# A change to a kernel

A Trainium2 kernel in raw Bass. Each change is traced through the code before it is run; then its result is given, and at the end why.

## The inputs

From the reference program:

~~~python
D_MODEL = 1024
BATCH = 1
SEQ = 1024
DEPTH = 1
DEC_BATCH = 8
DEC_SEQ = 4
PAST_LEN = 4096
PAGE_SIZE = 128
N_META = 16
MIX_WIDTH = D_MODEL
GLA_HEADS = 4
GLA_DV = MIX_WIDTH // 2 // GLA_HEADS
GLA_DK = GLA_DV // 2
GLA_GATE_RANK = 16
GLA_TAU = 16.0
GLA_CHUNK = 64
MLA_HEADS = 8
MLA_DV = MIX_WIDTH // 2 // MLA_HEADS
MLA_NOPE = 64
MLA_ROPE = 32
MLA_Q_LORA = 384
MLA_KV_LORA = 256
MLA_SCALE = (MLA_NOPE + MLA_ROPE) ** -0.5
ROPE_BASE = 10000.0
Q_BLOCK = 128
D_FF = 2816
CONV_W = 3
DN_ALPHA = (2.0 * DEPTH) ** 0.25
DN_BETA = (8.0 * DEPTH) ** -0.25
NORM_EPS = 1e-5
NEG_INF = -1e30
IN_SIZES = (GLA_HEADS * GLA_DK, GLA_HEADS * GLA_DK, GLA_HEADS * GLA_DV, GLA_HEADS * GLA_DV,
            GLA_GATE_RANK, MLA_Q_LORA, MLA_KV_LORA, MLA_ROPE)
IN_OFFSETS = tuple(int(o) for o in np.cumsum(IN_SIZES)[:-1])
IN_COLS = int(sum(IN_SIZES))
V_START = 2 * GLA_HEADS * GLA_DK
V_END = V_START + GLA_HEADS * GLA_DV
kernel_name = 'hymba_gla_mla_deepnorm_step'
~~~

The reference program's inputs, by name, type and shape:

~~~text
x_prompt: float32 [1, 1024, 1024]
x_sample: float32 [8, 4, 1024]
cache_ckv: float32 [320, 128, 256]
cache_krope: float32 [320, 128, 32]
page_table: int32 [8, 32]
state_gla: float32 [8, 4, 64, 128]
state_conv: float32 [8, 2, 2816]
meta_tokens: float32 [16, 1024]
ln_emb_g: float32 [1024]
ln_emb_b: float32 [1024]
w_in: float32 [1024, 2224]
w_gate_up: float32 [16, 256]
b_gate: float32 [256]
gla_norm_g: float32 [128]
mla_q_norm_g: float32 [384]
mla_kv_norm_g: float32 [256]
w_uq: float32 [384, 768]
w_uk: float32 [256, 512]
w_uv: float32 [256, 512]
w_o: float32 [1024, 1024]
ln1_g: float32 [1024]
ln1_b: float32 [1024]
w_ffn_in: float32 [1024, 5632]
conv_w: float32 [3, 2816]
conv_b: float32 [2816]
w_down: float32 [2816, 1024]
ln2_g: float32 [1024]
ln2_b: float32 [1024]
~~~

## The kernel

This version passes the check below. Parts that the changes do not touch are left out, as marked.

~~~python
from contextlib import ExitStack
import numpy as np
import concourse.bass as bass
from concourse import mybir
ALU = mybir.AluOpType
ACT = mybir.ActivationFunctionType
AX = mybir.AxisListType
F32 = mybir.dt.float32
F32R = mybir.dt.float32r
I32 = mybir.dt.int32
P = 128
D = 1024
# ... lines 13 to 31 left out
FC = DFF // P
# ... lines 33 to 80 left out
def build(nc, ins, outs):
    with ExitStack() as ctx:
# ... lines 83 to 251 left out
        def norm_rstd(j, n):
            r = stat[0:n, 16 * j + 14:16 * j + 15]
            pool_settle(nc.gpsimd.tensor_scalar(r, stat[0:n, 16 * j + 13:16 * j + 14], EPS, None, ALU.add))
            return nc.gpsimd.tensor_tensor(r, r, mhalf[0:n, 0:1], ALU.pow)
        def norm_apply(j, n, x, g=lng, b=lnb):
            dve_settle(nc.vector.scalar_tensor_tensor(out=x, in0=x, scalar=stat[0:n, 16 * j + 12:16 * j + 13],
                                                      in1=g[0:n, :], op0=ALU.subtract, op1=ALU.mult))
            return nc.vector.scalar_tensor_tensor(out=x, in0=x, scalar=stat[0:n, 16 * j + 14:16 * j + 15],
                                                  in1=b[0:n, :], op0=ALU.mult, op1=ALU.add)
        def dve_ab(dve):
# ... lines 262 to 290 left out
            dve_settle(nc.vector.tensor_scalar(first_row[:, :], ps[:, 1, P:P + 2 * DEC_B], lane[:, 0:1], None, add))
            nc.vector.tensor_copy(rope_at[:, :], first_row[:, :])
            for s in range(4):
                last = nc.vector.tensor_scalar(row_at[:, :, s], first_row[:, :], 4.0, float(s), mult, add)
# ... lines 295 to 307 left out
            nc.vector.tensor_tensor(x2, krt[:, 2, :, :], krt[:, 3, :, :], ALU.add)
# ... lines 309 to 322 left out
        def cumulate(dve, m):
# ... lines 324 to 328 left out
            dve_settle(nc.vector.tensor_tensor_scan(t_x[:, m, :], scanm[:, :], t_b[:, m, :], 0.0, ALU.mult, ALU.add))
# ... lines 330 to 358 left out
        def pool_ab(pool):
# ... lines 360 to 373 left out
            for j, n in enumerate((QL, KVL)):
                last = nc.gpsimd.tensor_scalar(mrow[:, :, 2 + j], mrow[:, :, j], 1.0 / n, EPS, ALU.mult, ALU.add)
# ... lines 376 to 612 left out
        mult, add, sub = ALU.mult, ALU.add, ALU.subtract
# ... lines 614 to 772 left out
        def dve_c(dve):
# ... lines 774 to 795 left out
            def states(i):
                for c in range(2):
# ... lines 798 to 801 left out
                    for m in range(2):
                        last = nc.vector.scalar_tensor_tensor(
                            out=sst[(n + 1) % 4][:, m, :], in0=sst[n % 4][:, m, :], scalar=ebl[:, m, 9 + n:10 + n],
                            in1=ps[:, 2 + c, P * m:P * m + P], op0=mult, op1=add)
# ... lines 806 to 829 left out
            for m in range(2):
                dve.wait_ge(u_done, m + 1)
                for b in range(DEC_B):
                    nc.vector.scalar_tensor_tensor(
                        out=s_in[:, m, b, :], in0=s_in[:, m, b, :], scalar=ebl[:, m, b:b + 1],
                        in1=ps[:, U_BANKS[m][b // 4], GV * (b % 4):GV * (b % 4) + GV], op0=mult, op1=add)
# ... lines 836 to 846 left out
        def pool_c(pool):
            for i in range(NT):
                r = rows(i)
                pool.wait_ge(osum_ready, i + 1)
                pool_settle(nc.gpsimd.tensor_scalar(orow[0:r, i % 2, 4:8], orow[0:r, i % 2, 0:4], 1.0 / GV, EPS, mult, add))
# ... lines 852 to 1024 left out
        def dve_prep(dve):
# ... lines 1026 to 1033 left out
            for g, key in enumerate(prep):
# ... lines 1035 to 1055 left out
                elif kind == "qr":
# ... lines 1057 to 1067 left out
                    nc.vector.tensor_tensor(qrot[i % 2][0:r, :, 0:16], rtmp[0:r, 0, :, :], rtmp[0:r, 1, :, :], sub)
                    last = nc.vector.tensor_tensor(qrot[i % 2][0:r, :, 16:32], rtmp[0:r, 2, :, :], rtmp[0:r, 3, :, :], add)
# ... lines 1070 to 1224 left out
        def dve_d(dve):
            dve_prep(dve)
            def maxes(k):
# ... lines 1228 to 1234 left out
                if what == "tail":
                    x, t = s[:, POS_T:SEQ], ps[:, 6 + k, X_TAIL:X_TAIL + N_META]
                    c = wide[:, SEQ:SEQ + 32]
                    last = dve_settle(nc.vector.tensor_tensor(x, x, c[:, 0:SEQ - POS_T], add))
                    nc.vector.tensor_tensor_reduce(out=s[:, 0:n], in0=s[:, 0:n], in1=wide[:, 0:1].broadcast_to((P, n)),
                                                   scale=-MLA_SCALE, scalar=-NEG, op0=add, op1=ALU.min, accum_out=m[:, 0:1])
                    dve_settle(nc.vector.tensor_tensor_reduce(out=t, in0=t, in1=c[:, SEQ - POS_T:32], scale=-MLA_SCALE, scalar=-NEG,
                                                              op0=add, op1=ALU.min, accum_out=m[:, 1:2]))
                    last = nc.vector.tensor_tensor(m[:, 2:3], m[:, 0:1], m[:, 1:2], ALU.min)
                else:
                    last = nc.vector.tensor_tensor_reduce(out=s[:, 0:n], in0=s[:, 0:n], in1=wide[:, SEQ - n:SEQ], scale=-MLA_SCALE,
                                                          scalar=-NEG, op0=add, op1=ALU.min, accum_out=m[:, 2:3])
# ... lines 1247 to 1258 left out
            def row_sums(j):
# ... lines 1260 to 1263 left out
                if what == "tail":
                    dve_settle(nc.vector.tensor_tensor(rsum[:, k, 0:1], rsum[:, k, 0:1], rsum[:, k, 1:2], add))
# ... lines 1266 to 1559 left out
        def wo_low_part(dve, n):
            k = W_ORDER[n]
            dve.wait_ge(wo_high, n + 1)
            nc.vector.tensor_tensor(wo_lo[:, k, :], wo_raw[:, k, :], wo_hi(k).bitcast(F32), sub).then_inc(wo_split, 1)
# ... lines 1564 to 1572 left out
        def dve_e(dve):
            dve.wait_ge(o_out, N_JOBS)
            dve.wait_ge(latent_stored, 96)
            def maxes(k):
# ... lines 1577 to 1581 left out
                if s is None:
                    dve_settle(nc.vector.tensor_tensor(x, x, consts[:, C_SN + NS * g:C_SN + NS * g + NS], add))
# ... lines 1584 to 1596 left out
            def accumulate(k):
# ... lines 1598 to 1603 left out
                else:
                    last = nc.vector.scalar_tensor_tensor(out=l, in0=sst_m[:, k - 1, M_L:M_L + 1], scalar=a,
                                                          in1=sst_m[:, k, M_SUM:M_SUM + 1], op0=mult, op1=add)
# ... lines 1607 to 1611 left out
                else:
                    last = nc.vector.scalar_tensor_tensor(out=o, in0=o, scalar=a, in1=ps[:, 7, 0:KVL], op0=mult, op1=add)
# ... lines 1614 to 1648 left out
        h1_ready = sem("h1_ready")
# ... lines 1650 to 1694 left out
        def cat_lo(dve, i):
            c = fcol(i)
            dve.wait_ge(cat_high, i + 1)
            nc.vector.tensor_tensor(cs_lo[i % 2][:, :, :], catT[:, :, c:c + P], cs_hi[i % 2][:, :, :].bitcast(F32),
                                    sub).then_inc(cat_split, 1)
# ... lines 1700 to 1719 left out
        def dve_f(dve):
            for j in range(4, KC):
                wo_low_part(dve, j)
            def h1_lo(i):
                for h in range(2):
                    dve.wait_ge(h1_high, 2 * i + h + 1)
                    for c, a, b in up_spans(i):
                        last = nc.vector.tensor_tensor(h1T_lo[:, 4 * h:4 * h + 4, c:c + b - a],
                                                       ps[:, 4 + h, :].rearrange("p (k t) -> p k t", k=4)[:, :, a:b],
                                                       h1T_hi[:, 4 * h:4 * h + 4, c:c + b - a].bitcast(F32), sub)
                    last.then_inc(h1_split, 1)
            def tile_sum(i):
# ... lines 1732 to 1736 left out
                dve_settle(nc.vector.scalar_tensor_tensor(out=x, in0=x, scalar=ALPHA,
                                                          in1=ps[0:r, b:b + 2, :].rearrange("p b c -> p (b c)"),
                                                          op0=mult, op1=add))
# ... lines 1740 to 1796 left out
                pe.wait_ge(cat_split, NT)
                for n in range(KC):
                    for h in range(2):
                        last = mix_part(i, n, h)
                        if n == KC - 1:
                            last.then_inc(mix_done, 1)
                    if n in (1, 3, 5):
                        last.then_inc(wo_read, 1)
            first_mix()
            turn_latents(pe)
            for i in range(1, NT - 1):
                mix(i)
                turn(i - 1)
            last_mix()
            turn(NT - 2)
            up_part(pe, 0, 1, 0)
            up_part(pe, 0, 1, 1)
            pe.wait_ge(h1_split, 2 * (NT - 1))
            up_part(pe, 0, 2, 0)
            turn(NT - 1)
            up_part(pe, 0, 2, 1)
        def pool_f(pool):
            for i in range(NT):
                r = frows(i)
                x = hr[i % 2][0:r, :]
                pool.wait_ge(stats_done, NT + i + 1)
                norm_rstd(i, r).then_inc(rstd_done, 1)
                pool.wait_ge(h1_ready, i + 1)
                pool.dma_start(h1_res[fcol(i):fcol(i) + r, :], x).then_inc(h1_stored[i % 2], 16)
        f_raw = [at(f"f_raw{i}", [P, 4, 2, P], E0 + 4096 * i) for i in range(2)]
        f_hi = [at(f"f_hi{i}", [P, 4, 2, P], E0 + 8192 + 8192 * i, F32R) for i in range(2)]
        f_lo = [at(f"f_lo{i}", [P, 4, 2, P], E0 + 12288 + 8192 * i, F32R) for i in range(2)]
        a11, a21 = f_raw[0][:, :, 0, :], f_raw[0][:, :, 1, :]
        a12, a22 = f_raw[1][:, :, 0, :], f_raw[1][:, :, 1, :]
        s_sum = [at(f"s_sum{i}", [P, 4, P], E0 + 113312 + 2048 * i)[:, :, :] for i in range(4)]
        op_hi = [at(f"op_hi{q}", [P, 4, P], E0 + 8192 + 4096 * q, F32R) for q in range(7)]
        op_lo = [at(f"op_lo{q}", [P, 4, P], E0 + 10240 + 4096 * q, F32R) for q in range(7)]
        t_hi = [at(f"t_hi{j}", [P, 4, HALF], E0 + 36864 + 8480 * j, F32R) for j in range(4)]
        t_lo = [at(f"t_lo{j}", [P, 4, HALF], E0 + 70784 + 8480 * j, F32R) for j in range(4)]
        t_sum = [at(f"t_sum{j}", [P, 4, HALF], E0 + 70784 + 8480 * j) for j in range(4)]
        b_raw = {(0, 0): at("b_raw00", [P, 4, HALF], E0 + 36864), (0, 1): at("b_raw01", [P, 4, HALF], E0 + 36864 + 16960),
                 (1, 1): t_sum[2], (1, 0): t_sum[3]}
        EXT = DEC_B * (DEC_T + 2)
        ext = at("ext", [P, EXT + 2 + SEQ], E0 + 104704)
        LC = EXT + SEQ
        conv = at("conv", [P, LC], E0 + 109024)
        old_rows = at("old_rows", [2 * DEC_B, DFF], E0 + 70784)
        oldT = at("oldT", [P, FC, DEC_B, 2], 2496)
        newT = at("newT", [P, FC, 18], E0 + 196544)
        gap_hi = at("gap_hi", [P, 4, T], E0 + 127936)
        gap_lo = at("gap_lo", [P, 4, T], E0 + 162240)
        GAP = slice(FIRST_UP + HALF, T)
        u2, u3, p1 = gap_hi[:, 0, GAP], gap_hi[:, 1, GAP], gap_hi[:, 2, GAP]
        gst = gap_lo[:, 0:2, FIRST_UP + HALF:FIRST_UP + HALF + (NS + SEQ) // 2]
        up = gap_lo[:, 2:4, GAP]
        g_res = nc.dram_tensor("g_res", (FC, P, NS + SEQ), F32, kind="Internal").ap()
        old_loaded = sem("old_loaded")
        old_turned = sem("old_turned")
        old_out = sem("old_out")
        f_loaded = [sem(f"f_loaded{i}") for i in range(2)]
        f_used = sem("f_used")
        a_mm = sem("a_mm")
        t_dve = sem("t_dve")
        t_pool = sem("t_pool")
        t_high = sem("t_high")
        t_split = sem("t_split")
        s_done = sem("s_done")
        op_high = sem("op_high")
        op_split = sem("op_split")
        prod_done = sem("prod_done")
        x_out = sem("x_out")
        acc_out = sem("acc_out")
        conv_act = sem("conv_act")
        conv_dve = sem("conv_dve")
        ext_old = sem("ext_old")
        g_done = sem("g_done")
        g_stored = sem("g_stored")
        new_kept = sem("new_kept")
        B_OF = ((0, 0), 1, 0, 2, (1, 0), (1, 1), 3)
        T_READY = (None, 2, 2, 4, None, None, 4)
        ACC = (0, 2, 4, 2, 0, 4, 2)
        FIRST_IN = (True, True, True, False, False, False, False)
        OP_OF = (a11, s_sum[1], s_sum[0], s_sum[2], a12, s_sum[3], a22)
        S_OF = (0, 2, 2, 3, 0, 4, 0)
        def product_count(c, q):
            return 7 * c - 5 + q
        def split_count(c, q):
            return 7 * c - 4 + q
        U2, U3, C22, C12, C21 = range(5)
        def p1_count(c):
            return 2 * c
        def ext_count(c):
            return 2 * c + 1
        def acc_count(c, what):
            return 5 * c - 2 + what
        def quarter(x, j, n):
            c = FIRST_UP + HALF * n
            return x[:, 4 * j:4 * j + 4, c:c + HALF]
        def b_part(q, x_hi, x_lo, k, c, n):
            o = B_OF[q]
            if isinstance(o, int):
                return [x[o][:, k, c:c + n] for x in (t_hi, t_lo)]
            j, half = o
            c += FIRST_UP + HALF * half
            return [x[:, 4 * j + k, c:c + n] for x in (x_hi, x_lo)]
        def load_unit(sp, c, h):
            w = ins["w_ffn_in"].rearrange("(k p) (u f) -> p k u f", p=P, u=2)
            for u in range(2):
                sp.dma_start(f_raw[h][:, :, u, :], w[:, 4 * h:4 * h + 4, u, bass.ds(c * P, P)]).then_inc(f_loaded[h], 16)
        def store_gated(sp, c):
            sp.wait_ge(g_done, c + 1)
            sp.dma_start(g_res[bass.ds(c, 1), :, :].rearrange("a p (b t) -> p (a b) t", b=2), gst).then_inc(g_stored, 16)
        def sp_g(sp):
            sp.wait_ge(cat_split, NT)
            sp.dma_start(old_rows[:, :], ins["state_conv"].rearrange("b j f -> (b j) f")).then_inc(old_loaded, 16)
            sp.wait_ge(wo_read, 1)
            load_unit(sp, 0, 0)
            load_unit(sp, 0, 1)
            for h in range(2):
                sp.wait_ge(op_split, h + 1)
                load_unit(sp, 1, h)
            with sp.Fori(1, FC - 1) as c:
                sp.wait_ge(s_done, 4 * c)
                sp.wait_ge(op_split, split_count(c, 0))
                load_unit(sp, c + 1, 0)
                sp.wait_ge(op_split, split_count(c, 6))
                load_unit(sp, c + 1, 1)
                store_gated(sp, c - 1)
            sp.wait_ge(h1_turned, 2 * NT)
            for m in range(2):
                load_d(sp, m)
            store_gated(sp, FC - 2)
        def up_part(pe, u, b, h):
            if u == 0 and b == 1:
                pe.wait_ge(op_split, h + 1)
            c0, n = UP[b]
            for k in range(4):
                last = mm3(ps[:, 3 * u + b, 0:n], [x[h][:, k, u, :] for x in (f_hi, f_lo)],
                           [x[:, 4 * h + k, c0:c0 + n] for x in (h1T_hi, h1T_lo)],
                           h == 0 and k == 0, h == 1 and k == 3)
            return last
        def pe_g(pe):
            for j in range(6):
                if j == 0:
                    pe.wait_ge(old_loaded, 16)
                    pe.wait_ge(stats_done, 2 * NT)
                for c in range(4 * j, min(4 * j + 4, FC)):
                    last = nc.tensor.transpose(ps[:, 6 + j // 3, 64 * (j % 3) + 16 * (c % 4):64 * (j % 3) + 16 * (c % 4) + 16],
                                               old_rows[:, P * c:P * c + P], ident[0:16, 0:16])
            last.then_inc(old_turned, 1)
            def product(c, q):
                pe.wait_ge(op_split, split_count(c, q))
                if T_READY[q]:
                    pe.wait_ge(t_split, T_READY[q])
                if q == 0:
                    pe.wait_ge(x_out, ext_count(c - 1))
                elif q == 1:
                    pe.wait_ge(acc_out, acc_count(c - 1, C21))
                elif q == 3:
                    pe.wait_ge(acc_out, acc_count(c, U2))
                elif q == 4:
                    pe.wait_ge(x_out, p1_count(c))
                elif q == 5:
                    pe.wait_ge(acc_out, acc_count(c, C22))
                for s, (c0, n) in enumerate(SUB):
                    for k in range(4):
                        (ah, al), (bh, bl) = (op_hi[q][:, k, :], op_lo[q][:, k, :]), b_part(q, h1T_hi, h1T_lo, k, c0, n)
# ... lines 1964 to 1980 left out
        def high(act, c, h):
            act.wait_ge(f_loaded[h], 32 * c + 32)
            nc.scalar.activation(f_hi[h][:, :, :, :], f_raw[h][:, :, :, :], ACT.Copy).then_inc(op_high, 1)
        def op_high_part(act, c, q):
            if q in (0, 4, 6):
                act.wait_ge(f_loaded[0 if q == 0 else 1], 32 * c + 32)
            else:
                act.wait_ge(s_done, 4 * c - 4 + S_OF[q])
# ... lines 1989 to 1992 left out
        def tap(act, c):
            act.wait_ge(x_out, ext_count(c))
            if not (isinstance(c, int) and c == 0):
# ... lines 1996 to 1999 left out
        def act_g(act):
# ... lines 2001 to 2012 left out
            op_high_part(act, 1, 0)
            op_high_part(act, 1, 1)
            act.wait_ge(a_mm, 1)
            nc.scalar.activation(ext[:, 0:EXT].rearrange("p (b j) -> p b j", b=DEC_B)[:, :, 2:],
                                 ps[:, 0, 0:NS].rearrange("p (b t) -> p b t", b=DEC_B), ACT.Copy)
            nc.scalar.activation(ext[:, EXT:EXT + 320], ps[:, 0, 34:354], ACT.Copy)
            nc.scalar.activation(ext[:, EXT + 320:EXT + 674], ps[:, 1, 0:354], ACT.Copy)
            nc.scalar.activation(ext[:, EXT + 674:EXT + 1026], ps[:, 2, 0:352], ACT.Copy).then_inc(x_out, 1)
            act.wait_ge(t_pool, 3)
            t_high_part(3)
            act.wait_ge(t_pool, 4)
            t_high_part(2)
            act.wait_ge(prod_done, 1)
            for q in range(2, 6):
                op_high_part(act, 1, q)
            tap(act, 0)
            def body(c, more):
                act.wait_ge(prod_done, product_count(c - 1, 6))
                op_high_part(act, c, 6)
                act.wait_ge(prod_done, product_count(c, 0))
                act.wait_ge(acc_out, acc_count(c - 1, C21))
                for s, (c0, n) in enumerate(SUB):
                    last = nc.scalar.activation(p1[:, c0:c0 + n], ps[:, s, 0:n], ACT.Copy)
                last.then_inc(x_out, 1)
                if more:
                    op_high_part(act, c + 1, 0)
                silu(act, c - 1)
                if more:
                    for q in range(1, 4):
                        act.wait_ge(prod_done, product_count(c, q))
                        op_high_part(act, c + 1, q)
                else:
                    act.wait_ge(op_split, split_count(c, 6))
                    step_high(act, 0)
                act.wait_ge(prod_done, product_count(c, 4))
                act.wait_ge(new_kept, c)
                nc.scalar.activation(ext[:, 0:EXT].rearrange("p (b j) -> p b j", b=DEC_B)[:, :, 2:],
                                     ps[:, 0, 0:NS].rearrange("p (b t) -> p b t", b=DEC_B), ACT.Copy)
                nc.scalar.activation(ext[:, EXT:EXT + 232], ps[:, 0, 34:266], ACT.Copy)
                nc.scalar.activation(ext[:, EXT + 232:EXT + 496], ps[:, 1, 0:264], ACT.Copy).then_inc(x_out, 1)
                if more:
                    op_high_part(act, c + 1, 4)
                    act.wait_ge(prod_done, product_count(c, 5))
                    op_high_part(act, c + 1, 5)
                else:
                    step_high(act, 1)
                act.wait_ge(g_done, c)
                tap(act, c)
            with act.Fori(1, FC - 1) as c:
                body(c, True)
            body(FC - 1, False)
        def low(dve, c, h):
            dve.wait_ge(op_high, 2 * c + (h + 1))
            nc.vector.tensor_tensor(f_lo[h][:, :, :, :], f_raw[h][:, :, :, :], f_hi[h][:, :, :, :].bitcast(F32),
                                    sub).then_inc(op_split, 1)
        def op_low_part(dve, c, q):
            dve.wait_ge(op_high, split_count(c, q))
            nc.vector.tensor_tensor(op_lo[q][:, :, :], OP_OF[q], op_hi[q][:, :, :].bitcast(F32), sub).then_inc(op_split, 1)
        def raw_block(eng, ops, j, n):
            eng.wait_ge(h1_split, 2 * (NT - n))
            ops.tensor_tensor(b_raw[j, n][:, :, :], quarter(h1T_hi, j, n).bitcast(F32), quarter(h1T_lo, j, n).bitcast(F32),
                              add).then_inc(t_pool if j else t_dve, 1)
        def late_tap(dve, c, j):
            if j:
                dve.wait_ge(conv_act, 2 * c + 1)
            else:
                dve.wait_ge(conv_dve, 2 * c + 1)
            nc.vector.scalar_tensor_tensor(out=conv[:, :], in0=ext[:, j:j + LC],
                                           scalar=vcol[:, bass.ds(c + V_ROWS["conv_w"] + j * FC, 1)],
                                           in1=conv[:, :], op0=mult, op1=add).then_inc(conv_dve, 1)
        def gated_up(dve, c):
            dve.wait_ge(conv_act, 2 * c + 2)
            dve.wait_ge(acc_out, acc_count(c, C21))
            if not (isinstance(c, int) and c == 0):
                dve.wait_ge(g_stored, 16 * c)
            n = (NS + SEQ) // 2
            nc.vector.tensor_tensor(gst[:, 0, 0:NS].rearrange("p (b t) -> p b t", b=DEC_B),
                                    conv[:, 0:EXT].rearrange("p (b j) -> p b j", b=DEC_B)[:, :, 0:DEC_T],
                                    up[:, 0, 0:NS].rearrange("p (b t) -> p b t", b=DEC_B), mult)
            m = HALF - NS - N_META_UP
# ... lines 2093 to 2098 stand in the diff
                dve.wait_ge(t_high, n)
                nc.vector.tensor_tensor(t_lo[j][:, :, :], t_sum[j][:, :, :], t_hi[j][:, :, :].bitcast(F32),
                                        sub).then_inc(t_split, 1)
            raw_block(dve, nc.vector, 0, 0)
            dve.wait_ge(old_turned, 1)
            dve.wait_ge(t_dve, 2)
            nc.vector.tensor_tensor(t_sum[0][:, :, :], b_raw[0, 1][:, :, :], b_raw[0, 0][:, :, :], sub).then_inc(t_dve, 1)
            dve.wait_ge(t_dve, 3)
            dve.wait_ge(t_pool, 1)
            nc.vector.tensor_tensor(t_sum[1][:, :, :], b_raw[1, 1][:, :, :], t_sum[0][:, :, :], sub).then_inc(t_dve, 1)
            dve.wait_ge(t_dve, 4)
            t_low_part(0, 1)
            op_low_part(dve, 1, 0)
            op_low_part(dve, 1, 1)
            dve.wait_ge(t_pool, 3)
            t_low_part(1, 2)
            dve.wait_ge(prod_done, 1)
            nc.vector.tensor_copy(up[:, 0, 0:354], ps[:, 3, 0:354]).then_inc(acc_out, 1)
            nc.vector.tensor_copy(up[:, 0, 354:HALF], ps[:, 4, 0:HALF - 354])
            nc.vector.tensor_copy(up[:, 1, 0:708 - HALF], ps[:, 4, HALF - 354:354])
            nc.vector.tensor_copy(up[:, 1, 708 - HALF:HALF], ps[:, 5, 0:352]).then_inc(acc_out, 1)
            t_low_part(3, 3)
            op_low_part(dve, 1, 2)
            t_low_part(2, 4)
            for q in range(3, 6):
                op_low_part(dve, 1, q)
            def body(c, more):
                late_tap(dve, c - 1, 1)
                op_low_part(dve, c, 6)
                if more:
                    op_low_part(dve, c + 1, 0)
                late_tap(dve, c - 1, 0)
                dve.wait_ge(prod_done, product_count(c, 1))
                dve.wait_ge(x_out, p1_count(c))
# ... lines 2133 to 2138 stand in the diff
                    last = nc.vector.tensor_tensor(u3[:, c0:c0 + n], ps[:, 2 + s, 0:n], p1[:, c0:c0 + n], add)
                last.then_inc(acc_out, 1)
                dve.wait_ge(acc_out, acc_count(c, U3))
                for s, (c0, n) in enumerate(SUB):
                    last = nc.vector.tensor_tensor(up[:, 1, c0:c0 + n], ps[:, 4 + s, 0:n], u3[:, c0:c0 + n], add)
                last.then_inc(acc_out, 1)
                if more:
                    for q in range(1, 5):
                        op_low_part(dve, c + 1, q)
                else:
                    step_low(dve, 0)
                dve.wait_ge(prod_done, product_count(c, 5))
                dve.wait_ge(acc_out, acc_count(c, U2))
                dve.wait_ge(new_kept, c)
                for s, (c0, n) in enumerate(SUB):
                    e = EXT + 496 + c0
                    last = nc.vector.tensor_tensor(ext[:, e:e + n], ps[:, 4 + s, 0:n], u2[:, c0:c0 + n], add)
                last.then_inc(acc_out, 1)
                if more:
                    op_low_part(dve, c + 1, 5)
                else:
                    step_low(dve, 1)
                dve.wait_ge(prod_done, product_count(c, 6))
                for s, (c0, n) in enumerate(SUB):
                    last = nc.vector.tensor_tensor(up[:, 0, c0:c0 + n], ps[:, 2 + s, 0:n], p1[:, c0:c0 + n], add)
                last.then_inc(acc_out, 1)
            with dve.Fori(1, FC - 1) as c:
                body(c, True)
# ... lines 2167 to 2186 stand in the diff
            pool.wait_ge(mix_done, 2 * NT)
            raw_block(pool, nc.gpsimd, 1, 0)
# ... lines 2189 to 2202 stand in the diff
                pool.wait_ge(x_out, ext_count(c))
                if not (isinstance(c, int) and c == 0):
                    pool.wait_ge(acc_out, acc_count(c, C12))
# ... lines 2206 to 2222 stand in the diff
        RAW, SPL = 4, 3
        d_raw = [at(f"d_raw{i}", [P, D], o) for i, o in enumerate((6400, 10496, E0 + 8192, E0 + 12288))]
        d_hi = [at(f"d_hi{i}", [P, D], o, F32R) for i, o in enumerate((E0, E0 + 113312, E0 + 24576))]
        d_lo = [at(f"d_lo{i}", [P, D], o, F32R) for i, o in enumerate((E0 + 4096, E0 + 117408, E0 + 28672))]
        g_raw = [at(f"g_raw{i}", [P, 3 * P], E0 + 121600 + 1536 * i) for i in range(RAW)]
        g_dec = at("g_dec", [P, FC, NS], E0 + 41472)
        g_hi = [at(f"g_hi{i}", [P, 3 * P], o, F32R) for i, o in enumerate((512, E0 + 16384, E0 + 19456))]
        g_lo = [at(f"g_lo{i}", [P, 3 * P], o, F32R) for i, o in enumerate((4864, E0 + 17920, E0 + 20992))]
        yd = at("yd", [NS, D], E0 + 36864)
        y = [at(f"y{i}", [P, D], E0 + 152512 + 4096 * i) for i in range(6)]
        new_rows = at("new_rows", [18, DFF], E0 + 177088)
        ln2g = at("ln2g", [P, D], E0 + 188352)
        ln2b = at("ln2b", [P, D], E0 + 192448)
        d_loaded = [sem(f"d_loaded{i}") for i in range(RAW)]
        g_dec_loaded = sem("g_dec_loaded")
        y_loaded = [sem(f"y_loaded{i}") for i in range(4)]
        d_high = sem("d_high")
        d_split = sem("d_split")
        d_used = sem("d_used")
        tile_done = sem("tile_done")
        y_summed = sem("y_summed")
        y_ready = sem("y_ready")
        y_stored = [sem(f"y_stored{i}") for i in range(3)]
        new_turned = sem("new_turned")
        new_out = sem("new_out")
        h_steps = [(g, k) for g in range(3) for k in range(FC)]
        h_tiles = [1, 2, 3, 0, 4, 5, 6, 7, 8]
        FIRST_SUM = (0, 3, 7)
        NK = len(h_steps)
        PIECE_AT = tuple(2 + (3 * i) // 2 for i in range(12))
        centered = {}
        def yrows(i):
            return NS if i == 0 else P
        def load_d(sp, m):
            g, k = h_steps[m]
            c, n = step_cols(g)
            sp.dma_start(d_raw[m % RAW][:, :], ins["w_down"][P * k:P * k + P, :]).then_inc(d_loaded[m % RAW], 16)
            if g == 0:
                sp.wait_ge(g_stored, 16 * (k + 1))
            sp.dma_start(g_raw[m % RAW][:, 0:n], g_res[k, :, c:c + n]).then_inc(d_loaded[m % RAW], 16)
        def step_cols(g):
            return NS + P * (H_GROUPS[g][0] - 1), P * len(H_GROUPS[g])
        def step_high(act, m):
            g, k = h_steps[m]
            act.wait_ge(d_loaded[m % RAW], 32 * (m // RAW + 1))
            n = step_cols(g)[1]
            nc.scalar.activation(g_hi[m % SPL][:, 0:n], g_raw[m % RAW][:, 0:n], ACT.Copy)
            nc.scalar.activation(d_hi[m % SPL][:, :], d_raw[m % RAW][:, :], ACT.Copy).then_inc(d_high, 1)
        def step_low(dve, m):
            g, k = h_steps[m]
            dve.wait_ge(d_high, m + 1)
            n = step_cols(g)[1]
            nc.vector.tensor_tensor(g_lo[m % SPL][:, 0:n], g_raw[m % RAW][:, 0:n], g_hi[m % SPL][:, 0:n].bitcast(F32), sub)
            nc.vector.tensor_tensor(d_lo[m % SPL][:, :], d_raw[m % RAW][:, :], d_hi[m % SPL][:, :].bitcast(F32),
                                    sub).then_inc(d_split, 1)
        Y_LOAD_AT = {(0, 4): 0, (0, 6): 1, (0, 8): 2, (1, 4): 3, (1, 6): 4, (1, 8): 5, (1, 12): 6, (2, 4): 7, (2, 6): 8}
        def sp_h(sp):
            sp.wait_ge(prod_done, product_count(FC - 1, 1))
            load_d(sp, 2)
            load_d(sp, 3)
            sp.wait_ge(prod_done, product_count(FC - 1, 6))
            for i in range(2):
                sp.wait_ge(h1_stored[i], 16 * (5 - i))
            for t, name in ((ln2g, "ln2_g"), (ln2b, "ln2_b")):
                sp.dma_start(t[:, :], ins[name].rearrange("(a d) -> a d", a=1).broadcast_to((P, D))).then_inc(gain_loaded, 16)
            for m in range(RAW, NK):
                if h_steps[m - RAW][0] == 1:
                    sp.wait_ge(d_used, m - RAW + 1)
                else:
                    sp.wait_ge(d_split, m - RAW + 1)
                if m == RAW + 2:
                    store_gated(sp, FC - 1)
                load_d(sp, m)
                if h_steps[m] == (0, FC - 1):
                    sp.dma_start(g_dec[:, :, :], g_res[:, :, 0:NS].rearrange("k p t -> p k t")).then_inc(g_dec_loaded, 16)
                if h_steps[m] == (0, 8):
                    sp.wait_ge(g_stored, 16 * FC)
                if h_steps[m] in Y_LOAD_AT:
                    j = Y_LOAD_AT[h_steps[m]]
                    i = h_tiles[j]
# ... lines 2303 to 2330 left out
        def dve_h(dve):
            def load_wait(j):
                dve.wait_ge(y_loaded[j % 4], 16 * (j // 4 + 1))
            def tile_sum(j, bank, c0=0, n=D):
                x = y[j % 6][:, c0:c0 + n]
                return nc.vector.scalar_tensor_tensor(out=x, in0=x, scalar=ALPHA,
                                                      in1=ps[:, bank:bank + 2, :].rearrange("p b c -> p (b c)")[:, c0:c0 + n],
                                                      op0=mult, op1=add)
            def decode_sum(j):
# ... lines 2340 to 2343 left out
                return nc.vector.scalar_tensor_tensor(out=x, in0=x, scalar=ALPHA, in1=yd[:, :], op0=mult, op1=add)
# ... lines 2345 to 2359 left out
            def tile_center(j):
# ... lines 2361 to 2365 left out
                nc.vector.scalar_tensor_tensor(out=x, in0=x, scalar=stat[0:r, 16 * j + 12:16 * j + 13],
                                               in1=ln2g[0:r, :], op0=sub, op1=mult).then_inc(dve_step, 1)
            def tile_scale(j):
# ... lines 2369 to 2372 left out
                nc.vector.scalar_tensor_tensor(out=x, in0=x, scalar=stat[0:r, 16 * j + 14:16 * j + 15],
                                               in1=ln2b[0:r, :], op0=mult, op1=add).then_inc(y_ready, 1)
# ... lines 2375 to 2566 left out
~~~

## The check

Each version is built for the chip and then run in the instruction-level simulator with its race detector on. The run must end, and the outputs must be finite and agree with the reference within bounds. A version can fail by a data race, a semaphore race, a deadlock, NaN or inf, wrong values, a read of memory that it has not written, or a refusal by the build. The simulator fills memory that was never written with NaN and refuses most reads of bytes that still belong to an earlier tile.

## Change 1, to the kernel above

~~~diff
--- before.py
+++ after.py
@@ -2093,6 +2093,19 @@
             nc.vector.tensor_tensor(gst[:, 0, NS:NS + m], conv[:, EXT:EXT + m], up[:, 0, NS + N_META_UP:HALF], mult)
             nc.vector.tensor_tensor(gst[:, 0, NS + m:n], conv[:, EXT + m:EXT + n - NS], up[:, 1, 0:n - NS - m], mult)
             nc.vector.tensor_tensor(gst[:, 1, :], conv[:, EXT + n - NS:LC], up[:, 1, n - NS - m:HALF], mult).then_inc(g_done, 1)
+        def s_part(ops, i):
+            out, x, y, op = ((s_sum[0], a21, a22, add), (s_sum[1], s_sum[0], a11, sub),
+                             (s_sum[2], a11, a21, sub), (s_sum[3], a12, s_sum[1], sub))[i]
+            ops.tensor_tensor(out, x, y, op).then_inc(s_done, 1)
+        def sums(dve, c):
+            for h in range(2):
+                dve.wait_ge(f_loaded[h], 32 * c + 32)
+            s_part(nc.vector, 0)
+            dve.wait_ge(s_done, 4 * c - 3)
+            s_part(nc.vector, 1)
+            s_part(nc.vector, 2)
+            dve.wait_ge(s_done, 4 * c - 2)
+            s_part(nc.vector, 3)
         def dve_g(dve):
             dve.wait_ge(h1_turned, 2 * NT)
             def t_low_part(j, n):
@@ -2133,6 +2146,8 @@
                 for s, (c0, n) in enumerate(SUB):
                     last = nc.vector.tensor_tensor(u2[:, c0:c0 + n], ps[:, 2 + s, 0:n], p1[:, c0:c0 + n], add)
                 last.then_inc(acc_out, 1)
+                if more:
+                    sums(dve, c + 1)
                 gated_up(dve, c - 1)
                 dve.wait_ge(prod_done, product_count(c, 3))
                 for s, (c0, n) in enumerate(SUB):
@@ -2167,20 +2182,6 @@
             body(FC - 1, False)
             late_tap(dve, FC - 1, 1)
             late_tap(dve, FC - 1, 0)
-        def sums(pool, c, n):
-            for i in n:
-                if i == 0:
-                    if not (isinstance(c, int) and c == 1):
-                        pool.wait_ge(op_split, split_count(c - 1, 5))
-                    for h in range(2):
-                        pool.wait_ge(f_loaded[h], 32 * c + 32)
-                out, x, y, op = ((s_sum[0], a21, a22, add), (s_sum[1], s_sum[0], a11, sub),
-                                 (s_sum[2], a11, a21, sub), (s_sum[3], a12, s_sum[1], sub))[i]
-                if i == 1:
-                    pool.wait_ge(s_done, 4 * c - 3)
-                if i == 3:
-                    pool.wait_ge(s_done, 4 * c - 2)
-                nc.gpsimd.tensor_tensor(out, x, y, op).then_inc(s_done, 1)
         def pool_g(pool):
             e = ext[:, 0:EXT].rearrange("p (b j) -> p b j", b=DEC_B)
             raw_block(pool, nc.gpsimd, 1, 1)
@@ -2189,14 +2190,20 @@
             for i in range(2):
                 pool.wait_ge(h1_stored[i], 16 * (5 - i))
             pool.wait_ge(h1_turned, 2 * NT)
-            sums(pool, 1, (0, 1))
+            for h in range(2):
+                pool.wait_ge(f_loaded[h], 64)
+            s_part(nc.gpsimd, 0)
+            pool.wait_ge(s_done, 1)
+            s_part(nc.gpsimd, 1)
             pool.wait_ge(t_dve, 4)
             pool.wait_ge(t_pool, 2)
             nc.gpsimd.tensor_tensor(t_sum[3][:, :, :], b_raw[1, 0][:, :, :], t_sum[1][:, :, :], sub).then_inc(t_pool, 1)
             pool.wait_ge(t_dve, 2)
             pool.wait_ge(t_pool, 1)
             nc.gpsimd.tensor_tensor(t_sum[2][:, :, :], b_raw[1, 1][:, :, :], b_raw[0, 1][:, :, :], sub).then_inc(t_pool, 1)
-            sums(pool, 1, (2, 3))
+            s_part(nc.gpsimd, 2)
+            pool.wait_ge(s_done, 2)
+            s_part(nc.gpsimd, 3)
             pool.wait_ge(old_out, 1)
             nc.gpsimd.tensor_copy(e[:, :, 0:2], oldT[:, 0, :, :]).then_inc(ext_old, 1)
             def keep(c):
@@ -2206,17 +2213,15 @@
                 nc.gpsimd.tensor_copy(newT[:, bass.ds(c, 1), 0:16].rearrange("p a (b j) -> p (a b) j", b=DEC_B), e[:, :, 4:6])
                 nc.gpsimd.tensor_copy(newT[:, bass.ds(c, 1), 16:18].rearrange("p a j -> p (a j)"),
                                       ext[:, EXT + SEQ:EXT + SEQ + 2]).then_inc(new_kept, 1)
-            def body(c, more):
+            def body(c):
                 pool.wait_ge(conv_dve, 2 * c)
                 nc.gpsimd.tensor_copy(e[:, :, 0:2], oldT[:, bass.ds(c, 1), :, :].rearrange("p a b j -> p (a b) j")
                                       ).then_inc(ext_old, 1)
-                if more:
-                    sums(pool, c + 1, range(4))
                 keep(c)
             keep(0)
             with pool.Fori(1, FC - 1) as c:
-                body(c, True)
-            body(FC - 1, False)
+                body(c)
+            body(FC - 1)
         H_GROUPS = ((1, 2, 3), (4, 5, 6), (7, 8))
         PAIRS = ((3, 0, 1), (2, 3, 0), (1, 2))
         DEC_BANK, TURN_BANK = 2, 3
~~~

### Trace

1. The hunks, in order.
 - Hunk 1 adds `s_part(ops, i)` and `sums(dve, c)`: f_raw (a11, a21, a12, a22), s_sum[0..3], s_done, f_loaded.
 - Hunk 2 calls `sums(dve, c + 1)` in the vector body, after the u2 writes and before `gated_up`.
 - Hunk 3 deletes the pool `sums`, with its waits on op_split (`split_count(c - 1, 5)`), f_loaded and s_done.
 - Hunk 4 writes the c = 1 sums inline on pool.
 - Hunk 5 takes `sums` out of the pool body, leaving the `oldT` copy and `keep(c)`.

2. Counts for c = 1 on pool. Before, part 0 waited on f_loaded[h] >= 32*1+32 = 64; now 64. Part 1 waited s_done >= 4*1-3 = 1; now 1. Part 3 waited s_done >= 4*1-2 = 2; now 2. The order 0, 1, t_sum[3], t_sum[2], 2, 3 is unchanged. The new code equals the old for c = 1, so this hunk closes.

3. Operands on the vector engine. `s_part(nc.vector, i)` takes `s_sum` views [P,4,P] F32 and a11 = `f_raw[0][:, :, 0, :]`, [P,4,P] with a step of 2P; all are SBUF, 128 partitions starting at 0, F32. A tensor_tensor with two SBUF inputs in the same quadrant is legal by the Trainium skill's VectorE page. `add` and `sub` are bound in the enclosing scope at `mult, add, sub = ALU.mult, ALU.add, ALU.subtract`, before `sums` is called. Legal.

4. Is a RAW across s_sum guarded? In `sums(dve, c)`, s_sum[1] = s_sum[0] - a11 waits s_done >= 4c-3. After the four sums for c-1, s_done = 4(c-1) = 4c-4; part 0 makes 4c-3. For c = 2: 5, from 4. Part 3 reads s_sum[1], waits 4c-2 = 6, which is parts 0 and 1. Could part 2 meet the 4c-2 in place of part 1? Parts 0, 1 and 2 are all on one in-order queue, and the old code had the same three on pool. The VectorE queue is strict FIFO, so increments come in order 0, 1, 2. Closes.
 At the change of engine: s_done 1..4 come from pool, 5.. from vector. Is the first vector increment ordered after pool's fourth? Vector reaches sums(2) in body(1) after `op_low_part(dve, 1, 5)` and `op_low_part(dve, 1, 6)`. Those wait op_high >= split_count(1, 5) = 8, and act's `op_high_part(act, 1, 5)` waits s_done >= 4*1-4+S_OF[5] = 4. So vector's increments come after s_done = 4, ordered through act. Closes.

5. The removed wait `op_split >= split_count(c - 1, 5)`. It guarded s_sum overwrites against reads by op_low_part(c-1, q) for q in 1, 2, 3, 5, through OP_OF. Now writer and those readers are both on vector. sums(c+1) in body(c) comes after op_low_part(c, 5), issued in body(c-1) (or the prologue for c = 1). The WAR on one engine is ordered by the sums' own `f_loaded[1] >= 32*(c+1)+32`, whose load sp issues only behind its `split_count(c, 6)` wait. Act also reads s_sum for op_hi: op_high_part(c, 5) is done before op_low_part(c, 5), since vector waited op_high >= split_count(c, 5); act's increments are in order, so q = 1, 2, 3 are done as well. Closes.

6. New cycles: vector now waits in body(c) on f_loaded[h] >= 32(c+1)+32. For c = 1 that is 96 on both, i.e. unit 2 loaded in halves 0 and 1 (two DMAs of 16 per half per unit). Who issues it? sp_g Fori trip c = 1: waits s_done >= 4c = 4, then op_split >= split_count(1, 0) = 3, load_unit(2, 0); then op_split >= split_count(1, 6) = 9, load_unit(2, 1). op_low_part(1, 6) is issued in body(1) before the sums: `op_low_part(dve, c, 6)`. op_split there: 2 (low) + 6 (q = 0..5) + 1 = 9. It is met before the sums.

7. What is between: `if more: op_low_part(dve, c + 1, 0)`: waits op_high >= split_count(2, 0) = 10, from act's op_high_part(c+1, 0), which waits f_loaded[0] >= 32*2+32 = 96, after p1 in act. This was there already. Then op_split is 10; sp's 9 is met before. So load_unit(2, 1) comes with no dependence on vector's later work.
 sp trip c = 2: does sp get past `store_gated(sp, c - 1)` of trip 1? That waits g_done >= 1, from gated_up(dve, 0), issued after sums(2) in body(1). sp had issued both loads of unit 2 before store_gated(0), so sums(2) does not need it. In trip 2 sp first needs s_done >= 8, made by sums(2) in body(1), and g_done from gated_up(0) in body(1). Both precede body(2). Then load_unit(3, 0) needs split_count(2, 0) = 10, made in body(1); load_unit(3, 1) needs split_count(2, 6) = 16, made at the head of body(2). sums(3) in body(2) waits for them. No cycle on sp.

8. Act's side: before sums in body(c), vector waits product(c, 1) and p1. PE product(c, 2..) need op_split (2, 3, ...) for c, made earlier. Act after p1(c): op_high_part(c+1, 0), silu(c-1), then for q = 1: wait product(c, 1), op_high_part(c+1, 1) waits s_done >= 4(c+1)-4+2 = 4c+2. Made by sums(c+1) on vector. Vector before sums does not wait on anything from act after silu. gated_up(c-1) after sums waits conv_act >= 2(c-1)+2 = 2c, from silu, issued before act's q = 1 part. No cycle.
 PE product(c, 3) waits acc_out >= acc_count(c, U2), already incremented before sums. Closes.

9. Does sp overwrite f_raw while vector's sums read it? load_unit(c+1, 0) waits s_done >= 4c: sums(c) all finished; same gate as before, and a12, a22 come under the same. But the readers of a11 by op_low(c, 0) and a12, a22 through split counts stay. Closes.

10. Pool's order. Did the removed sums carry something for pool's body? `keep(c)` waits x_out and acc_out(c, C12) itself; the oldT copy waits conv_dve >= 2c. Writes to e[:, :, 0:2] after conv_dve are unchanged. ext_old(c) earlier than before: tap waits ext_old in left-out lines; earlier arrival only. Pool's trip c: `ext_old` increment c+1, and keep's first copy reads e[:, :, 4:6], gated by x_out. Closes.
 The f_loaded waits on pool vanish from the loop: does a later pool wait need them? Not in printed lines.

11. Fori bounds: sums(c+1) for c = 1..20 covers units 2..21; the last body has more False. s_done final 4*21 = 84; `op_high_part(21, 5)` needs 84. With FC = 22, matched. The tail step loads (`load_d`, m = 2, 3) write E0+8192, over op_hi, not changed. d_hi[1] at E0+113312, over s_sum[0] and [1]: act's step_high(1) in the last body comes after op_split(21, 6), so after s_sum reads by op_low(21, 5); the sum writes were before those. s_sum[0..3] spans E0+113312..121504, and g_raw starts E0+121600. Closes.

12. Does the race detector see a vector overwrite of s_sum for c = 2 against pool's reads and writes? Pool's part 3 (reads s_sum[1]) is ordered by s_done = 4 through act, as in step 4. WAR on vector itself: s_sum[0] is rewritten by part 0 of c+1 after part 1 of c read it, one trip earlier. Same-engine WAR: part 0 of the next c follows many waits, among them op_high >= split_count(c, 6), whose act side for q = 5 waited s_done = 4c, so it is semaphore ordered. op_low_part(c, 5) as the last s_sum[3] reader, overwritten by part 3: sp's load of f_raw[1] for c+1 waits op_split(c, 6), so f_loaded carries the completion. Closes.

13. Weighing: no fault is found. The riskiest access is the vector write of s_sum[0] in `sums(dve, c + 1)` with the pool's op_split wait gone; `f_loaded[1] >= 32*(c+1)+32`, behind sp's `split_count(c, 6)` wait, closes it. The worst deadlock candidate, vector waiting on a load gated by vector's own op_low_part(c, 6), is closed because that is issued earlier in the body. The forecast is that it passes.

Verdict before the run: it passes the check (chance of passing: 85 in 100).

### Result

The version passed the check. It also gave the right result on a Trainium2 chip.

## Why change 1 passed

A near version failed with a data race:

~~~text
RaceCondition: Single-core race (core 0)
WRITE(s_sum2_190) without proper synchronization with prior op READ(hr1_179) that updates h1_stored1 to 64, but this WRITE only waited on h1_stored1 >= 48. The prior op is SDMA packets on SWDGE queue 0 (qPoolDynamic) engines 0,1,2,3,4,5,6,7,8,9,10,11,12,13,14,15 (#105 on engine 0).
Prior Instruction I-13379 :  PL DMACopy wait:S[h1_ready]>=8 out=[dt.float32@h1_res_set+966656:[[1024, 128], [1, 1024]]] in=[dt.float32@hr1_179_set:[[1024, 128], [1, 1024]]] queue=qPoolDynamic mode=Copy oob_is_err=True cce_op=AluOpType.bypass single_packet=False ant_dge_precooked=False  update:S[h1_stored1]+=16
[cut]
~~~

From that version to this one (the hunks that bear on the fault; 2 others are left out):

~~~diff
--- before.py
+++ after.py
@@ -2119,5 +2123,4 @@
             t_low_part(0, 1)
             op_low_part(dve, 1, 0)
-            sums(dve, 1)
             op_low_part(dve, 1, 1)
             dve.wait_ge(t_pool, 3)
@@ -2188,4 +2191,9 @@
                 pool.wait_ge(h1_stored[i], 16 * (5 - i))
             pool.wait_ge(h1_turned, 2 * NT)
+            for h in range(2):
+                pool.wait_ge(f_loaded[h], 64)
+            s_part(nc.gpsimd, 0)
+            pool.wait_ge(s_done, 1)
+            s_part(nc.gpsimd, 1)
             pool.wait_ge(t_dve, 4)
             pool.wait_ge(t_pool, 2)
@@ -2194,4 +2202,7 @@
             pool.wait_ge(t_pool, 1)
             nc.gpsimd.tensor_tensor(t_sum[2][:, :, :], b_raw[1, 1][:, :, :], b_raw[0, 1][:, :, :], sub).then_inc(t_pool, 1)
+            s_part(nc.gpsimd, 2)
+            pool.wait_ge(s_done, 2)
+            s_part(nc.gpsimd, 3)
             pool.wait_ge(old_out, 1)
             nc.gpsimd.tensor_copy(e[:, :, 0:2], oldT[:, 0, :, :]).then_inc(ext_old, 1)
~~~

The easiest place to break it is the first unit's sums. `s_sum[2]` shares bytes with `hr1`, as the near version's message implies. Pool stores `hr` tiles to `h1_res` by DMA, and each store adds 16 to `h1_stored[i % 2]`. Odd tiles 1, 3, 5 and 7 bring `h1_stored[1]` to 64; the message's store (`h1_ready` >= 8, tile 7) is the last.

The near version ran `sums(dve, 1)` on vector, whose write of `s_sum[2]` was ordered only behind 48, so that store could still be reading `hr1`. Here all four parts of unit 1 stay on pool, after `pool.wait_ge(h1_stored[i], 16 * (5 - i))`, which waits for 80 and 64. The rule is that an engine's reuse of a buffer must be ordered after the DMA reading it has finished; here that is done by waiting for its full completion count. The message shows the checker's side, and the Trainium skill's DMA page says only the full count means that the DMA has finished.

Vector's first sums, unit 2, inherit the order: `op_low_part(dve, 1, 5)` waits on act, which waited for `s_done` >= 4, all from pool after the store waits. Later trips are ordered by `op_high` and `f_loaded`. No loop closes, because sp's load needs `split_count(c, 6)`, made before the sums.

The trace in hindsight. The forecast was right. Step 2 decided it by finding unit 1's order and counts on pool unchanged, but did not name `h1_stored` or the overlap with `hr1`, the risk the near run exposed. Step 4 supplied the other half: vector's sums follow `s_done` = 4 through act. Step 13 ranked the later overwrite of `s_sum[0]` as riskiest; the near run points to the first write of `s_sum[2]`. Recounted, 8, 9, 10, 16 and 84 hold. Steps 8 and 10 lean on the left-out bodies of `silu` and `tap`. The pass and the chip run settle the deadlock doubt for this version.

To carry over. When work that first writes a reused buffer moves between engines, check that the new engine, directly or through a chain of semaphores, inherits the wait for the full count of the DMA still reading those bytes; here that meant keeping the first unit on pool.
